# A change to a kernel

A Trainium2 kernel in Tile. Each change is traced through the code before it is run; then its result is given, and at the end why.

## The inputs

From the reference program:

~~~python
D_MODEL = 2048
BATCH = 1
SEQ = 512
DEPTH = 1
CHUNK = 64
GDN_HEAD_DIM = 128
GDN_WIDTH = D_MODEL // 2
GDN_HEADS = GDN_WIDTH // GDN_HEAD_DIM
SC_WIDTH = D_MODEL - GDN_WIDTH
GDN_CONV = 4
SC_CONV = 3
FFN_CONV = 3
N_MEM = 256
XATTN_HEADS = 4
XATTN_HEAD_DIM = D_MODEL // XATTN_HEADS
D_FF = ((8 * D_MODEL // 3 + 255) // 256) * 256
N_MIX_IN = 4 * GDN_WIDTH + 2 * GDN_HEADS + 3 * SC_WIDTH
EPS = 1e-6
kernel_name = 'hybrid_gdn_shortconv_memxattn_convffn'
_drawn_inputs = setup_inputs
def setup_inputs(seed: int = 0) -> dict:
    key = jax.random.key(seed)
    ks = jax.random.split(key, 24)
    L, D = DEPTH, D_MODEL
    out_scale = (3 * DEPTH) ** -0.5
    def normal(k, shape, std):
        return jax.random.normal(k, shape, jnp.float32) * std
    def gain(k, shape):
        return 1.0 + normal(k, shape, 0.02)
    dt = jnp.exp(jax.random.uniform(ks[6], (L, GDN_HEADS), jnp.float32,
                                    math.log(1e-3), math.log(1e-1)))
    return {
        'x': normal(ks[0], (BATCH, SEQ, D), 1.0),
        'mem': normal(ks[1], (BATCH, N_MEM, D), 1.0),
        'mix_norm': gain(ks[2], (L, D)),
        'w_mix_in': normal(ks[3], (L, D, N_MIX_IN), D ** -0.5),
        'gdn_conv': normal(ks[4], (L, GDN_CONV, 3 * GDN_WIDTH), GDN_CONV ** -0.5),
        'gdn_a_log': jnp.log(jax.random.uniform(ks[5], (L, GDN_HEADS), jnp.float32, 1.0, 16.0)),
        'gdn_dt_bias': dt + jnp.log(-jnp.expm1(-dt)),
        'gdn_out_norm': gain(ks[7], (L, GDN_HEAD_DIM)),
        'sc_conv': normal(ks[8], (L, SC_CONV, SC_WIDTH), SC_CONV ** -0.5),
        'w_mix_out': normal(ks[9], (L, D, D), D ** -0.5 * out_scale),
        'xattn_norm': gain(ks[10], (L, D)),
        'mem_norm': gain(ks[11], (L, D)),
        'w_xq': normal(ks[12], (L, D, D), D ** -0.5),
        'w_xk': normal(ks[13], (L, D, D), D ** -0.5),
        'w_xv': normal(ks[14], (L, D, D), D ** -0.5),
        'w_xo': normal(ks[15], (L, D, D), D ** -0.5 * out_scale),
        'ffn_norm': gain(ks[16], (L, D)),
        'w_ffn_up': normal(ks[17], (L, D, 2 * D_FF), D ** -0.5),
        'ffn_conv': normal(ks[18], (L, FFN_CONV, 2 * D_FF), FFN_CONV ** -0.5),
        'w_ffn_down': normal(ks[19], (L, D_FF, D), D_FF ** -0.5 * out_scale),
        'final_norm': gain(ks[20], (D,)),
    }
def setup_inputs(seed=0):
    import zlib
    import numpy as np
    out = dict(_drawn_inputs(seed))
    spreads = {}
    factors = {'mix_norm': 3.627,
     'gdn_out_norm': 24.706,
     'xattn_norm': 8.0,
     'mem_norm': 8.0,
     'ffn_norm': 21.286,
     'final_norm': 8.252}
    for name, (base, spread) in spreads.items():
        noise = np.random.default_rng([zlib.crc32(name.encode()), seed]).standard_normal(out[name].shape)
        drawn = base * np.exp(spread * noise) if base else spread * noise
        out[name] = __import__('jax').numpy.asarray(drawn.astype(out[name].dtype))
    for name, factor in factors.items():
        out[name] = (out[name] * factor).astype(out[name].dtype)
    return out
~~~

## The kernel

This version passes the check below.

~~~python
from contextlib import ExitStack
import numpy as np
import concourse.bass as bass
import concourse.tile as tile
from concourse import mybir
from concourse._compat import with_exitstack
F32 = mybir.dt.float32
F32R = mybir.dt.float32r
AF = mybir.ActivationFunctionType
ALU = mybir.AluOpType
AX = mybir.AxisListType
P = 128
S = 512
D = 2048
KT = D // P
H = 8
NMEM = 256
XH = 4
XD = D // XH
DFF = 5632
NF = DFF // P
FC = 4
EPS = 1e-6
NEG = -1.0e30
B = 32
NB = P // B
G = 8
CB = B // G
C_MIXN, C_XN, C_MEMN, C_FFNN, C_FINN = 0, 16, 32, 48, 64
C_GCONV = 80
C_SCONV = C_GCONV + 24 * 4
C_FCONV = C_SCONV + 8 * 3
C_GAIN = C_FCONV + 88 * 3
C_ALOG = C_GAIN + 1
C_DTB = C_ALOG + 8
NCOL = C_DTB + 8
M_ID, M_U, M_ADDU, M_STRU, M_BLK = range(5)
NMASK = 5
def masks():
    r = np.arange(P)
    row, col = r[:, None], r[None, :]
    out = np.zeros((P, NMASK, P), np.float32)
    out[:, M_ID] = row == col
    out[:, M_U] = row <= col
    out[:, M_ADDU] = np.where(row <= col, 0.0, NEG)
    out[:, M_STRU] = row < col
    out[:, M_BLK] = row // B == col // B
    return out
def identities():
    out = np.zeros((4 * NB, G, CB, B), np.float32)
    for c in range(B):
        out[:, c // CB, c % CB, c] = 1.0
    return out.reshape(P, CB, B)
@with_exitstack
def trunk(ctx: ExitStack, tc: tile.TileContext, g):
    nc = tc.nc
    cpool = ctx.enter_context(tc.tile_pool(name="cpool", bufs=1))
    tp = ctx.enter_context(tc.tile_pool(name="tp", bufs=66))
    wp = ctx.enter_context(tc.tile_pool(name="wp", bufs=4))
    sp = ctx.enter_context(tc.tile_pool(name="sp", bufs=2))
    psm = ctx.enter_context(tc.tile_pool(name="psm", bufs=3, space=bass.MemoryType.PSUM))
    psg = ctx.enter_context(tc.tile_pool(name="psg", bufs=5, space=bass.MemoryType.PSUM))
    dpool = ctx.enter_context(tc.tile_pool(name="dpool", bufs=1, space=bass.MemoryType.DRAM))
    wk_d = dpool.tile([KT, P, XH * NMEM], F32, tag="wk_d", name="wk_d")
    mo_d = dpool.tile([2 * XH, P, D], F32, tag="mo_d", name="mo_d")
    x1_d = dpool.tile([KT, P, S], F32, tag="x1_d", name="x1_d")
    nd_d = [dpool.tile([4, NB, B, B], F32, tag=f"nd_d{i}", name=f"nd_d{i}") for i in range(2)]
    xd_d = [dpool.tile([4, NB, B, B], F32, tag=f"xd_d{i}", name=f"xd_d{i}") for i in range(2)]
    y_d = dpool.tile([H, P, S], F32, tag="y_d", name="y_d")
    gc_d = dpool.tile([4, H, P], F32, tag="gc_d", name="gc_d")
    uid = [0]
    def nm(s):
        uid[0] += 1
        return f"{s}_{uid[0]}"
    def T(s, dt=F32):
        return tp.tile([P, S], dt, tag="t", name=nm(s))
    def PM(s="pm"):
        return psm.tile([P, S], F32, tag="pm", name=nm(s))
    def PG(s="pg"):
        return psg.tile([P, S], F32, tag="pg", name=nm(s))
    def v4(ap):
        return ap.rearrange("p (j c) -> p j c", j=4)
    def f(ap):
        return ap.bitcast(F32)
    def bc(ap, n):
        return ap.unsqueeze(2).broadcast_to([P, ap.shape[1], n])
    cols = cpool.tile([P, NCOL], F32, tag="cols", name="cols")
    nc.sync.dma_start(cols, g["cols"])
    mk = cpool.tile([P, NMASK, P], F32, tag="mk", name="mk")
    ones = cpool.tile([P, P], F32, tag="ones", name="ones")
    nc.vector.memset(ones, 1.0)
    def col(c, n=1):
        return cols[:, c : c + n]
    def mrep(i):
        return mk[:, i : i + 1, :].broadcast_to([P, 4, P])
    cst = cpool.tile([P, 4], F32, tag="cst", name="cst")
    nc.vector.memset(cst[:, 0:1], EPS)
    nc.scalar.copy(cst[:, 2:3], cst[:, 0:1])
    nc.vector.memset(cst[:, 1:2], 128.0 * EPS * 4.0 * EPS)
    hgain = cpool.tile([P, 1], F32, tag="hgain", name="hgain")
    nc.vector.tensor_scalar(hgain, col(C_GAIN), 0.5, None, op0=ALU.mult)
    def wpiece(src):
        st = wp.tile([P, 1024], F32, tag="wst", name=nm("wst"), bufs=3)
        shape = list(src.shape)
        stv = st
        if len(shape) == 3:
            stv = st.rearrange("p (a b) -> p a b", a=shape[1])
        nc.sync.dma_start(stv, src)
        hi = wp.tile([P, 1024], F32R, tag="whi", name=nm("whi"))
        lo = wp.tile([P, 1024], F32R, tag="wlo", name=nm("wlo"))
        nc.scalar.copy(hi, st)
        nc.vector.tensor_tensor(lo, st, f(hi), op=ALU.subtract)
        return hi, lo
    def split(t, s):
        th, tl = T(s + "h", F32R), T(s + "l", F32R)
        nc.scalar.copy(th, t)
        nc.vector.tensor_tensor(tl, t, f(th), op=ALU.subtract)
        return th, tl
    def mm3(ps, wh, wl, xh, xl, first, last):
        nc.tensor.matmul(ps, wh, xh, start=first, stop=False)
        nc.tensor.matmul(ps, wh, xl, start=False, stop=False)
        nc.tensor.matmul(ps, wl, xh, start=False, stop=last)
    def proj(src, xs, ps, kt=KT, per=8, ready=None):
        for i in range(kt // per):
            hi, lo = ready[i] if ready else wpiece(src(i))
            for k in range(per):
                kk = i * per + k
                xh, xl = xs[kk]
                mm3(ps, hi[:, k * P : (k + 1) * P], lo[:, k * P : (k + 1) * P], xh, xl, kk == 0, kk == kt - 1)
    clock = [0.0]
    chains = []
    def weave(chain, wait):
        chains.append([chain, clock[0] + wait])
    def tick(cost):
        clock[0] += cost
        for c in list(chains):
            if c[1] <= clock[0]:
                held = next(c[0], None)
                if held is None:
                    chains.remove(c)
                else:
                    clock[0] += held[0]
                    c[1] = clock[0] + held[1]
    tiles = []
    for h in range(H):
        tiles += [4 * h + t for t in range(4)]
    for i in range(8):
        tiles += [32 + t * 8 + i for t in (1, 2, 0)]
    order = [(t, i) for t in tiles for i in range(2)]
    ahead = []
    def wproj(ps, xs):
        for i in range(2):
            while order and len(ahead) < 2:
                ahead.append(wpiece(g["w_mix"][order.pop(0)]))
            hi, lo = ahead.pop(0)
            for k in range(8):
                kk = i * 8 + k
                mm3(ps, hi[:, k * P : (k + 1) * P], lo[:, k * P : (k + 1) * P], *xs[kk], kk == 0, kk == KT - 1)
                tick(0.65)
    def rsqrt(ms, ps, scale, bias):
        n = ms.shape[1]
        def tmp(s2):
            if n >= 256:
                return T(s2)[:, :n]
            return sp.tile([P, n], F32, tag=f"rs{n}{s2}", name=nm(s2))
        y = tmp("rsy")
        nc.scalar.activation(y, ps, AF.Ln, scale=scale, bias=bias)
        nc.scalar.activation(y, y, AF.Exp, scale=-0.5)
        t = tmp("rst")
        nc.vector.tensor_tensor(t, y, y, op=ALU.mult)
        nc.vector.scalar_tensor_tensor(t, t, -0.5, ms, op0=ALU.mult, op1=ALU.mult)
        nc.vector.scalar_tensor_tensor(y, t, 1.5, y, op0=ALU.add, op1=ALU.mult)
        return y
    def rstd(ps, ms):
        nc.vector.tensor_scalar(ms, ps, 1.0 / D, EPS, op0=ALU.mult, op1=ALU.add)
        return rsqrt(ms, ps, 1.0 / D, cst[:, 0:1])
    def rstd_rows(accs):
        n = accs[0].shape[1]
        ps = PM("psn")[:, :n]
        for i, acc in enumerate(accs):
            nc.tensor.matmul(ps, ones, acc, start=i == 0, stop=i == len(accs) - 1)
        return rstd(ps, T("ms")[:, :n])
    def add_squares(acc, x, first):
        if first:
            nc.scalar.activation(acc, x, AF.Square)
        else:
            sq = T("sq")[:, : x.shape[1]]
            nc.scalar.activation(sq, x, AF.Square)
            nc.gpsimd.tensor_tensor(acc, acc, sq, op=ALU.add)
    macc = cpool.tile([P, S], F32, tag="macc", name="macc")
    mws, m2s = [], []
    early = {}
    for i in range(KT // 2):
        m2 = T("mem")
        nc.scalar.dma_start(m2.rearrange("p (k m) -> p k m", k=2), g["mem"][2 * i : 2 * i + 2].rearrange("k p m -> p k m"))
        m2s.append(m2)
    with tc.manual_schedule(engines={mybir.EngineType.Activation, mybir.EngineType.DVE, mybir.EngineType.SP}):
        for i in range(KT // 2):
            if i in (0, 2):
                early[0, i // 2] = wpiece(g["w_xk"][0, i // 2])
            mh, ml = T("mwh", F32R), T("mwl", F32R)
            for k in range(2):
                sl = slice(k * NMEM, (k + 1) * NMEM)
                c = col(C_MEMN + 2 * i + k)
                nc.scalar.activation(mh[:, sl], m2s[i][:, sl], AF.Identity, scale=c)
                nc.vector.scalar_tensor_tensor(ml[:, sl], m2s[i][:, sl], c, f(mh)[:, sl], op0=ALU.mult, op1=ALU.subtract)
                mws.append((mh[:, sl], ml[:, sl]))
    rmem = cpool.tile([P, 2, NMEM], F32, tag="rmem", name="rmem")
    def mem_norm():
        for i in range(KT // 2):
            add_squares(macc, m2s[i], i == 0)
        rmem_t = rstd_rows([macc[:, :NMEM], macc[:, NMEM:]])
        for k in range(2):
            nc.vector.tensor_copy(rmem[:, k, :], rmem_t)
    def mem_proj(w, then=None):
        out = []
        for n2 in range(KT // 2):
            ps = PM("psk")
            for q in range(2):
                first = [early[0, i] for i in range(2)] if then and n2 == 0 and q == 0 else None
                proj(lambda i: w[2 * n2 + q, i], mws, ps[:, q * NMEM : (q + 1) * NMEM], ready=first)
            if then and n2 == 0:
                then()
            t = T("kt")
            nc.vector.tensor_tensor(t.rearrange("p (q m) -> p q m", q=2), ps.rearrange("p (q m) -> p q m", q=2), rmem, op=ALU.mult)
            th, tl = T("kth", F32R), T("ktl", F32R)
            nc.scalar.copy(th, t)
            nc.vector.tensor_tensor(tl, t, f(th), op=ALU.subtract)
            for q in range(2):
                out.append((th[:, q * NMEM : (q + 1) * NMEM], tl[:, q * NMEM : (q + 1) * NMEM]))
        return out
    kts = mem_proj(g["w_xk"], mem_norm)
    nc.sync.dma_start(mk, g["masks"])
    ident = mk[:, M_ID, :]
    idb = cpool.tile([P, CB, B], F32, tag="idb", name="idb")
    nc.sync.dma_start(idb, g["idb"])
    xacc = cpool.tile([P, S], F32, tag="xacc", name="xacc")
    xts = []
    for i in range(KT):
        xt = T("x0")
        nc.gpsimd.dma_start(xt, g["x"][i])
        add_squares(xacc, xt, i == 0)
        xts.append(xt)
        wkt = [T("wka"), T("wkb")]
        for q in range(2):
            hi, lo = wpiece(g["w_xq"][i, q])
            ps = PG("pswk")
            for hh in range(2):
                for k in range(4):
                    kk = (2 * q + hh) * 4 + k
                    kl = hh * 4 + k
                    mm3(ps[:, hh * NMEM : (hh + 1) * NMEM], hi[:, kl * P : (kl + 1) * P], lo[:, kl * P : (kl + 1) * P], kts[kk][0], kts[kk][1], k == 0, k == 3)
            nc.scalar.activation(wkt[q], ps, AF.Identity, scale=col(C_XN + i))
            nc.scalar.dma_start(wk_d[i][:, q * S : (q + 1) * S], wkt[q])
    vts = mem_proj(g["w_xv"])
    NG = 2 * H
    wba = T("wba")[:, : KT * NG].rearrange("p (k n) -> p k n", k=KT)
    nc.sync.dma_start(wba, g["w_ba"])
    wb = T("wbs", F32R).rearrange("p (k n) -> p k n", k=KT)
    nc.scalar.copy(wb[:, :, 0:NG], wba)
    nc.vector.tensor_tensor(wb[:, :, NG:], wba, f(wb[:, :, 0:NG]), op=ALU.subtract)
    r0 = rstd_rows([xacc])
    hs = []
    for hd in range(XH):
        for ng in range(4):
            while len(hs) < min(KT, (hd * 4 + ng + 1) * KT // 13 + 1):
                i = len(hs)
                nc.vector.scalar_tensor_tensor(xts[i], xts[i], col(C_MIXN + i), r0, op0=ALU.mult, op1=ALU.mult)
                hs.append(split(xts[i], "h"))
            pss = [PG("psmo") for _ in range(2)]
            for q in range(2):
                hi, lo = wpiece(g["w_xo"][hd, ng, q])
                for mt in range(2):
                    for k in range(2):
                        kk = q * 2 + k
                        vh, vl = vts[hd * 4 + kk]
                        msl = slice(mt * P, (mt + 1) * P)
                        wsl = slice(k * S, (k + 1) * S)
                        nc.tensor.matmul(pss[mt], vh[:, msl], hi[:, wsl], start=kk == 0, stop=False)
                        nc.tensor.matmul(pss[mt], vh[:, msl], lo[:, wsl], start=False, stop=False)
                        nc.tensor.matmul(pss[mt], vl[:, msl], hi[:, wsl], start=False, stop=kk == 3)
            for mt in range(2):
                mt_t = T("mo")
                nc.scalar.copy(mt_t, pss[mt])
                nc.scalar.dma_start(mo_d[2 * hd + mt][:, ng * S : (ng + 1) * S], mt_t)
    def C32(s):
        return cpool.tile([P, 4, H], F32, tag=s, name=s)
    def rep4(ap):
        return ap.unsqueeze(1).broadcast_to([P, 4, H])
    beta, gr, tmp1 = C32("beta"), C32("gr"), C32("tmp1")
    gc, gl, kd, egl = C32("gc"), C32("gl"), C32("kd"), C32("egl")
    def gates(ps):
        rows = T("rows")[: 4 * H]
        nc.scalar.copy(rows, ps[: 4 * H])
        yield 0, 1.5
        pst = PG("psbt")
        for j in range(4):
            nc.tensor.transpose(pst[:, j * 4 * H : (j + 1) * 4 * H], rows[:, j * P : (j + 1) * P], ident[: 4 * H, : 4 * H])
        bat2 = cpool.tile([P, 4, 4 * H], F32, tag="bat2", name="bat2")
        nc.vector.tensor_copy(bat2, pst[:, : 16 * H].rearrange("p (j n) -> p j n", j=4))
        bat = cpool.tile([P, 4, 2 * H], F32, tag="bat", name="bat")
        nc.vector.tensor_tensor(bat, bat2[:, :, : 2 * H], bat2[:, :, 2 * H :], op=ALU.add)
        nc.scalar.activation(beta, bat[:, :, 0:8], AF.Exp, scale=-1.0)
        nc.vector.tensor_scalar(beta, beta, 1.0, None, op0=ALU.add)
        nc.vector.reciprocal(beta, beta)
        nc.vector.tensor_tensor(gr, bat[:, :, 8:16], rep4(col(C_DTB, 8)), op=ALU.add)
        nc.vector.scalar_tensor_tensor(tmp1, gr, -1.0, gr, op0=ALU.mult, op1=ALU.max)
        nc.scalar.activation(tmp1, tmp1, AF.Exp, scale=-1.0)
        nc.scalar.activation(tmp1, tmp1, AF.Ln, bias=1.0)
        nc.vector.scalar_tensor_tensor(gr, gr, 0.0, tmp1, op0=ALU.max, op1=ALU.add)
        na = cpool.tile([P, H], F32, tag="na", name="na")
        nc.scalar.activation(na, col(C_ALOG, 8), AF.Exp)
        nc.vector.scalar_tensor_tensor(gr, gr, -1.0, rep4(na), op0=ALU.mult, op1=ALU.mult)
        yield 0.9, 8.0
        psc = PG("psgc")
        gr2 = gr.rearrange("p j h -> p (j h)")
        nc.tensor.matmul(psc[:, 0:32], mk[:, M_U, :], gr2, start=True, stop=True)
        nc.tensor.matmul(psc[:, 32:64], ones, gr2, start=True, stop=True)
        nc.vector.tensor_copy(gc.rearrange("p j h -> p (j h)"), psc[:, 0:32])
        nc.vector.tensor_copy(gl.rearrange("p j h -> p (j h)"), psc[:, 32:64])
        nc.vector.tensor_tensor(kd, gl, gc, op=ALU.subtract)
        nc.scalar.activation(kd, kd, AF.Exp)
        nc.scalar.activation(egl, gl, AF.Exp)
        yield 0.9, 1.5
        psg_t = PG("psgt")
        nc.tensor.transpose(psg_t[0:32, 0:P], gc.rearrange("p j h -> p (j h)"), ident)
        gct = cpool.tile([32, P], F32, tag="gct", name="gct")
        nc.scalar.copy(gct, psg_t[0:32, 0:P])
        nc.gpsimd.dma_start(gc_d.rearrange("j h c -> (j h) c"), gct)
        yield 0.2, 0
    psba = PM("psba")
    for k in range(KT):
        nc.tensor.matmul(psba[: 2 * NG], wb[:, k], hs[k][0], start=k == 0, stop=False)
        nc.tensor.matmul(psba[:NG], wb[:, k, 0:NG], hs[k][1], start=False, stop=k == KT - 1)
    weave(gates(psba), 0)
    def conv(ps, acc, c, taps):
        nc.scalar.activation(acc, ps, AF.Identity, scale=col(c + taps - 1))
        for i in range(1, taps):
            nc.vector.scalar_tensor_tensor(acc[:, i:], ps[:, : S - i], col(c + taps - 1 - i), acc[:, i:], op0=ALU.mult, op1=ALU.add)
    ys = [None] * KT
    def qkvz(h):
        out = []
        for t in range(3):
            ps = PM("psq")
            wproj(ps, hs)
            acc = T("cv")
            conv(ps, acc, C_GCONV + (t * 8 + h) * 4, 4)
            th = T("th")
            nc.scalar.activation(th, acc, AF.Tanh, scale=0.5)
            nc.vector.scalar_tensor_tensor(acc, th, 1.0, acc, op0=ALU.add, op1=ALU.mult)
            out.append(acc)
        z = T("z")
        weave(delta(h, *out, z), 6.0)
        ps = PM("psz")
        wproj(ps, hs)
        nc.scalar.activation(z, ps, AF.Tanh, scale=0.5)
        nc.vector.scalar_tensor_tensor(z, z, 1.0, ps, op0=ALU.add, op1=ALU.mult)
    def four(ps, lhs, rhs):
        for j in range(4):
            nc.tensor.matmul(v4(ps)[:, j], lhs(j), rhs(j), start=True, stop=True)
    def delta(h, q, k, v, z):
        q4, k4, v4_ = v4(q), v4(k), v4(v)
        gb = T("gb")
        nc.gpsimd.dma_start(v4(gb), gc_d[:, h, :].unsqueeze(0).broadcast_to([P, 4, P]))
        dt = T("dt")
        for j in range(4):
            nc.vector.scalar_tensor_tensor(v4(dt)[:, j], v4(gb)[:, j], gc[:, j, h : h + 1], mk[:, M_ADDU, :], op0=ALU.subtract, op1=ALU.add)
        nc.scalar.activation(dt, dt, AF.Exp)
        qd, ke = T("qd"), gb
        nc.scalar.activation(ke, gb, AF.Exp)
        nc.gpsimd.tensor_tensor(qd, ke, q, op=ALU.mult)
        nc.gpsimd.tensor_tensor(ke, ke, k, op=ALU.mult)
        dts = T("dts")
        nc.gpsimd.tensor_tensor(v4(dts), v4(dt), mrep(M_STRU), op=ALU.mult)
        pst = PG("pskt")
        for j in range(4):
            nc.tensor.transpose(v4(pst)[:, j], k4[:, j], ident)
        yield 0.5, 0
        ss = sp.tile([P, 4], F32, tag="ss", name=nm("ss"))
        junk = T("junk")
        for j in range(4):
            nc.scalar.activation(v4(junk)[:, j], v4(pst)[:, j], AF.Square, accum_out=ss[:, j : j + 1])
        nc.vector.tensor_scalar(ss, ss, 4.0 * EPS, None, op0=ALU.add)
        bk = sp.tile([P, 4], F32, tag="bk", name=nm("bk"))
        nc.vector.reciprocal(bk, ss)
        nc.vector.tensor_tensor(bk, bk, beta[:, :, h], op=ALU.mult)
        nk = sp.tile([P, 4], F32, tag="nk", name=nm("nk"))
        nc.scalar.activation(nk, ss, AF.Ln, scale=0.25)
        nc.scalar.activation(nk, nk, AF.Exp, scale=0.5)
        kx = T("kx")
        nc.vector.tensor_tensor(v4(kx), v4(pst), bc(kd[:, :, h], P), op=ALU.mult)
        psk = PG("pskk")
        four(psk, lambda j: k4[:, j], lambda j: k4[:, j])
        yield 0.9, 0
        nt = T("nt")
        for j in range(4):
            nc.vector.scalar_tensor_tensor(v4(nt)[:, j], v4(psk)[:, j], bk[:, j : j + 1], v4(dts)[:, j], op0=ALU.mult, op1=ALU.mult)
        psq = PG("pskq")
        four(psq, lambda j: k4[:, j], lambda j: q4[:, j])
        nc.vector.tensor_tensor(dt, psq, dt, op=ALU.mult)
        at = dt
        yield 0.9, 0
        psv = PG("psvt")
        for j in range(4):
            nc.tensor.transpose(v4(psv)[:, j], v4_[:, j], ident)
        nc.vector.tensor_tensor(v4(v), v4(psv), bc(nk, P), op=ALU.mult)
        yield 0.5, 2.5
        nd = T("nd")
        nc.vector.tensor_tensor(v4(nd), v4(nt), mrep(M_BLK), op=ALU.mult)
        ndc = T("ndc")[:, : 4 * B].rearrange("p (j c) -> p j c", j=4)
        nc.vector.tensor_reduce(ndc, v4(nd).rearrange("p j (b c) -> p j c b", c=B), axis=AX.X, op=ALU.add)
        nc.sync.dma_start(nd_d[h % 2].rearrange("j b r c -> (b r) j c"), ndc)
        ab = []
        for i in range(2):
            t = T("ab")
            src = nd_d[h % 2][:, :, i * B // 2 : (i + 1) * B // 2, :].rearrange("j b r c -> (j b) (r c)")
            nc.sync.dma_start(t, src.unsqueeze(1).broadcast_to([4 * NB, G, B * B // 2]))
            ab.append(t.rearrange("p (r c) -> p r c", c=B))
        x = T("xb")[:, : CB * B].rearrange("p (c r) -> p c r", c=CB)
        nc.gpsimd.tensor_copy(x, idb)
        tm = T("tm")
        yield 0, 12.0
        for m in range(B - 1):
            r = B - 1 - m
            t = tm[:, : r * CB].rearrange("p (c i) -> p c i", c=CB)
            am = ab[m // (B // 2)][:, m % (B // 2), m + 1 :].unsqueeze(1).broadcast_to([P, CB, r])
            nc.vector.tensor_tensor(t, am, x[:, :, m : m + 1].broadcast_to([P, CB, r]), op=ALU.mult)
            nc.vector.tensor_tensor(x[:, :, m + 1 :], x[:, :, m + 1 :], t, op=ALU.subtract)
            if m % 3 == 2:
                yield 0, 2.5
        nc.sync.dma_start(xd_d[h % 2].rearrange("j b (g c) r -> (j b g) c r", g=G), x)
        xd = T("xd")[:, : 4 * B].rearrange("p (j r) -> p j r", j=4)
        nc.sync.dma_start(xd, xd_d[h % 2].rearrange("j b c r -> (b c) j r"))
        pt = T("pt")
        blk = mk[:, M_BLK, :].rearrange("p (b c) -> p b c", c=B).unsqueeze(1).broadcast_to([P, 4, NB, B])
        nc.vector.tensor_tensor(v4(pt).rearrange("p j (b c) -> p j b c", c=B), xd.unsqueeze(2).broadcast_to([P, 4, NB, B]), blk, op=ALU.mult)
        yield 0, 9.0
        psa = PG("psa")
        for j in range(4):
            nc.tensor.transpose(v4(psa)[:, j], v4(pt)[:, j], ident)
        bt = T("bt")
        nc.scalar.copy(bt, psa)
        yield 0.5, 1.2
        for s in (32, 64):
            pairs = [(slice(2 * i * s, (2 * i + 1) * s), slice((2 * i + 1) * s, (2 * i + 2) * s)) for i in range(P // (2 * s))]
            ps1 = PG("ps1")
            ww = T("ww")
            for ev, od in pairs:
                for j in range(4):
                    nc.tensor.matmul(v4(ps1)[od, j, ev], v4(nt)[ev, j, od], v4(bt)[ev, j, ev], start=True, stop=True)
                nc.scalar.copy(v4(ww)[od, :, ev], v4(ps1)[od, :, ev])
            yield 0.5, 1.2
            ps2 = PG("ps2")
            for ev, od in pairs:
                for j in range(4):
                    nc.tensor.matmul(v4(ps2)[ev, j, od], v4(ww)[od, j, ev], v4(pt)[od, j, od], start=True, stop=True)
            if s == 32:
                ev, od = pairs[0]
                for j in range(4):
                    nc.tensor.matmul(v4(ps2)[od, j, ev], v4(pt)[od, j, od], v4(ww)[od, j, ev], start=True, stop=True)
                nc.vector.tensor_tensor(v4(bt)[od, :, ev], v4(bt)[od, :, ev], v4(ps2)[od, :, ev], op=ALU.subtract)
            for ev, od in pairs:
                nc.vector.tensor_tensor(v4(pt)[ev, :, od], v4(pt)[ev, :, od], v4(ps2)[ev, :, od], op=ALU.subtract)
            yield 0.7, 1.5
        pso = PG("pso")
        st = None
        for j in range(4):
            r = v4(v)[:, j]
            if j:
                pr = PG("pr")
                nc.tensor.matmul(pr[:, :P], v4(ke)[:, j], st, start=True, stop=True)
                nc.vector.tensor_tensor(r, r, pr[:, :P], op=ALU.subtract)
                yield 0.3, 1.0
            pv = PG("pv")
            nc.tensor.matmul(pv[:, :P], v4(pt)[:, j], r, start=True, stop=True)
            vn = sp.tile([P, P], F32, tag="vn", name=nm("vn"))
            nc.scalar.activation(vn, pv[:, :P], AF.Identity, scale=bk[:, j : j + 1])
            yield 0.3, 1.2
            if j:
                nc.tensor.matmul(v4(pso)[:, j], st, v4(qd)[:, j], start=True, stop=False)
            nc.tensor.matmul(v4(pso)[:, j], vn, v4(at)[:, j], start=j == 0, stop=True)
            if j < 3:
                pss = PG("pss")
                nc.tensor.matmul(pss[:, :P], v4(kx)[:, j], vn, start=True, stop=True)
                sn = sp.tile([P, P], F32, tag="st", name=nm("st"))
                if j:
                    nc.vector.scalar_tensor_tensor(sn, st, egl[:, j, h : h + 1], pss[:, :P], op0=ALU.mult, op1=ALU.add)
                else:
                    nc.vector.tensor_copy(sn, pss[:, :P])
                st = sn
            yield 0.6, 1.2
        s1 = T("s1")
        nc.scalar.activation(q, q, AF.Square, scale=0.128)
        nc.scalar.activation(s1, pso, AF.Square)
        nc.gpsimd.tensor_tensor(s1, s1, q, op=ALU.add)
        yield 0, 3.0
        psn = PG("psn")
        nc.tensor.matmul(psn, ones, s1, start=True, stop=True)
        nc.scalar.activation(s1, psn, AF.Ln, bias=cst[:, 1:2], scale=1.0 / P)
        nc.scalar.activation(s1, s1, AF.Exp, scale=-0.5)
        y = T("y")
        nc.vector.scalar_tensor_tensor(y, pso, hgain, s1, op0=ALU.mult, op1=ALU.mult)
        nc.gpsimd.tensor_tensor(y, y, z, op=ALU.mult)
        nc.sync.dma_start(y_d[h], y)
        yield 0.9, 0
    for h in range(H):
        qkvz(h)
    for i in range(8):
        for t in (1, 2, 0):
            ps = PM("pssc")
            wproj(ps, hs)
            if t == 1:
                cg = T("cg")
                nc.scalar.copy(cg, ps)
            elif t == 2:
                nc.vector.tensor_tensor(cg, ps, cg, op=ALU.mult)
                y = T("ysc")
                c = C_SCONV + 3 * i
                nc.scalar.activation(y, cg, AF.Identity, scale=col(c + 2))
                for a in (1, 2):
                    nc.vector.scalar_tensor_tensor(y[:, a:], cg[:, : S - a], col(c + 2 - a), y[:, a:], op0=ALU.mult, op1=ALU.add)
            else:
                nc.vector.tensor_tensor(y, ps, y, op=ALU.mult)
        ys[8 + i] = y
    while chains:
        tick(1.0)
    for h in range(H):
        ys[h] = T("yg")
        nc.sync.dma_start(ys[h], y_d[h])
    yp = [split(y, "yp") for y in ys]
    acc1 = cpool.tile([P, S], F32, tag="macc", name="acc1")
    x1p = []
    for n in range(KT):
        ps = PM("psx1")
        proj(lambda i: g["w_mo"][n, i], yp, ps)
        x0 = T("x0r")
        nc.sync.dma_start(x0, g["x"][n])
        nc.vector.tensor_tensor(x0, ps, x0, op=ALU.add)
        nc.sync.dma_start(x1_d[n], x0)
        add_squares(acc1, x0, n == 0)
        x1p.append(split(x0, "x1"))
    rs1 = cpool.tile([P, 4], F32, tag="rs1", name="rs1")
    nrs = cpool.tile([P, 4], F32, tag="nrs", name="nrs")
    def att_norm():
        psr = PG("psr")
        for j in range(4):
            nc.tensor.matmul(psr[:, j : j + 1], acc1[:, j * P : (j + 1) * P], ones[:, 0:1], start=True, stop=True)
        ms4 = cpool.tile([P, 4], F32, tag="ms4", name="ms4")
        nc.vector.tensor_scalar(rs1, rstd(psr[:, 0:4], ms4), XD**-0.5, None, op0=ALU.mult)
        nc.vector.tensor_scalar(nrs, rs1, -1.0, None, op0=ALU.mult)
    pth = [T("pth", F32R) for _ in range(8)]
    ptl = [T("ptl", F32R) for _ in range(8)]
    probs = []
    def turn():
        while probs:
            j, gq, pr = probs.pop(0)
            pt4 = PG("ppt")
            for a in range(4):
                nc.tensor.transpose(v4(pt4)[:, a], v4(pr)[:, a], ident)
            for a in range(4):
                dst = slice(j * P, (j + 1) * P)
                nc.scalar.copy(pth[4 * gq + a][:, dst], v4(pt4)[:, a])
                nc.vector.tensor_tensor(ptl[4 * gq + a][:, dst], v4(pt4)[:, a], f(pth[4 * gq + a])[:, dst], op=ALU.subtract)
    for half in range(2):
        for gq in range(2):
            pss = [(PG if gq else PM)("pss") for _ in range(2)]
            for kp in range(KT // 2):
                hi, lo = wpiece(wk_d[2 * kp : 2 * kp + 2, :, gq * S : (gq + 1) * S].rearrange("k p m -> p k m"))
                for tq in range(2):
                    tsl = slice((2 * half + tq) * P, (2 * half + tq + 1) * P)
                    for k in range(2):
                        kk = 2 * kp + k
                        xh, xl = x1p[kk]
                        wsl = slice(k * S, (k + 1) * S)
                        nc.tensor.matmul(pss[tq], xh[:, tsl], hi[:, wsl], start=kk == 0, stop=False)
                        nc.tensor.matmul(pss[tq], xh[:, tsl], lo[:, wsl], start=False, stop=False)
                        nc.tensor.matmul(pss[tq], xl[:, tsl], hi[:, wsl], start=False, stop=kk == KT - 1)
            turn()
            if half == 0 and gq == 0:
                att_norm()
            for tq in range(2):
                j = 2 * half + tq
                s3 = pss[tq].rearrange("p (h m) -> p h m", h=2)
                mx = sp.tile([P, 2], F32, tag="mx", name=nm("mx"))
                nc.vector.tensor_reduce(mx, s3, axis=AX.X, op=ALU.max)
                nc.vector.tensor_scalar(mx, mx, nrs[:, j : j + 1], None, op0=ALU.mult)
                pr = T("pr")
                p3 = pr.rearrange("p (h m) -> p h m", h=2)
                sm = sp.tile([P, 2], F32, tag="sm", name=nm("sm"))
                for hh in range(2):
                    nc.scalar.activation(p3[:, hh], s3[:, hh], AF.Exp, bias=mx[:, hh : hh + 1], scale=rs1[:, j : j + 1], accum_out=sm[:, hh : hh + 1])
                nc.vector.reciprocal(sm, sm)
                nc.vector.tensor_tensor(p3, p3, bc(sm, NMEM), op=ALU.mult)
                probs.append((j, gq, pr))
    pp = list(zip(pth, ptl))
    acc2 = cpool.tile([P, S], F32, tag="xacc", name="acc2")
    x2, x2p = [], []
    x2s = []
    def out_proj(n, part):
        if part == 0:
            x2s.append((PM("psx2"), *wpiece(mo_d[:, :, n * P : (n + 1) * P].rearrange("k p n -> p k n"))))
        ps, hi, lo = x2s[n]
        for k in range(4 * part, 4 * part + 4):
            mm3(ps, hi[:, k * P : (k + 1) * P], lo[:, k * P : (k + 1) * P], *pp[k], k == 0, k == 7)
    for n in range(2):
        out_proj(n, 0)
    turn()
    for n in range(KT):
        if n >= 2:
            out_proj(n, 0)
        out_proj(n, 1)
        ps = x2s[n][0]
        x1 = T("x2")
        nc.sync.dma_start(x1, x1_d[n])
        nc.vector.tensor_tensor(x1, ps, x1, op=ALU.add)
        add_squares(acc2, x1, n == 0)
        th, tl = T("x2h", F32R), T("x2l", F32R)
        c = col(C_FFNN + n)
        nc.scalar.activation(th, x1, AF.Identity, scale=c)
        nc.vector.scalar_tensor_tensor(tl, x1, c, f(th), op0=ALU.mult, op1=ALU.subtract)
        x2.append(x1)
        x2p.append((th, tl))
    r2 = []
    acc3 = cpool.tile([P, S], F32, tag="macc", name="acc3")
    def ffn_up(c):
        out = []
        for i in range(FC * c, FC * c + FC):
            us = []
            for t in (i, NF + i):
                ps = PM("psu")
                proj(lambda i2: g["w_up"][t, i2], x2p, ps)
                if not r2:
                    r2.append(rstd_rows([acc2]))
                u = T("u")
                nc.vector.tensor_tensor(u, ps, r2[0], op=ALU.mult)
                cv = T("ucv")
                cc = C_FCONV + 3 * t
                nc.scalar.activation(cv, u, AF.Identity, scale=col(cc + 2))
                for a in (1, 2):
                    nc.vector.scalar_tensor_tensor(cv[:, a:], u[:, : S - a], col(cc + 2 - a), cv[:, a:], op0=ALU.mult, op1=ALU.add)
                us.append(cv)
            nc.scalar.activation(us[0], us[0], AF.Silu)
            nc.vector.tensor_tensor(us[0], us[0], us[1], op=ALU.mult)
            out.append(split(us[0], "hd"))
        return out
    def ffn_down(c, hid):
        for n2 in range(KT // 2):
            hi, lo = wpiece(g["w_dn"][c, n2])
            for q in range(2):
                n = 2 * n2 + q
                ps = PG("psd")
                for k in range(FC):
                    o = k * 2 * P + q * P
                    mm3(ps, hi[:, o : o + P], lo[:, o : o + P], hid[k][0], hid[k][1], k == 0, k == FC - 1)
                nc.vector.tensor_tensor(x2[n], ps, x2[n], op=ALU.add)
    def ffn_down_last(c, hid):
        S2 = S // 2
        for half in range(2):
            ts = slice(half * S2, (half + 1) * S2)
            for n2 in range(KT // 2):
                hi, lo = wpiece(g["w_dn"][c, n2])
                for q in range(2):
                    n = 2 * n2 + q
                    ps = PG("psd")[:, :S2]
                    for k in range(FC):
                        o = k * 2 * P + q * P
                        mm3(ps, hi[:, o : o + P], lo[:, o : o + P], hid[k][0][:, ts], hid[k][1][:, ts], k == 0, k == FC - 1)
                    xn = x2[n][:, ts]
                    nc.vector.tensor_tensor(xn, ps, xn, op=ALU.add)
                    if n == KT - 1:
                        last = T("sq")[:, :S2]
                        nc.scalar.activation(last, xn, AF.Square)
                    else:
                        add_squares(acc3[:, ts], xn, n == 0)
            r3 = rstd_rows([acc3[:, ts], last])
            if half == 0:
                nc.scalar.activation(cst[:, 3:4], r3[:, 0:1], AF.Ln)
            for n in range(KT):
                if n % 2 == 0:
                    o2 = T("o")
                o = o2[:, (n % 2) * S2 : (n % 2 + 1) * S2]
                xn = x2[n][:, ts]
                c2 = col(C_FINN + n)
                if n in (1, 4, 7, 9, 12, 14):
                    nc.scalar.activation(xn, xn, AF.Identity, scale=c2)
                    nc.gpsimd.tensor_tensor(o, xn, r3, op=ALU.mult)
                else:
                    nc.vector.scalar_tensor_tensor(o, xn, c2, r3, op0=ALU.mult, op1=ALU.mult)
                if n % 2:
                    nc.sync.dma_start(g["out"][n - 1 : n + 1, :, ts].rearrange("k p s -> p k s"), o2.rearrange("p (k s) -> p k s", k=2))
    prev = None
    for c in range(NF // FC):
        hid = ffn_up(c)
        if prev is not None:
            ffn_down(c - 1, prev)
        prev = hid
    ffn_down_last(NF // FC - 1, prev)
def kernel(**inputs):
    import concourse.bacc as bacc
    from concourse.bass_utils import run_bass_kernel_spmd
    a = {k: np.asarray(v) for k, v in inputs.items()}
    W = 1024
    def tiles(w):
        n = w.shape[1] // P
        return np.ascontiguousarray(w.reshape(2, 8, P, n, P).transpose(3, 0, 2, 1, 4)).reshape(n, 2, P, 1024)
    wm = a["w_mix_in"][0]
    order = []
    for h in range(H):
        for t in range(4):
            order.append(wm[:, t * W + h * P : t * W + (h + 1) * P])
    order.append(wm[:, 4 * W + 2 * H :])
    w_mix = tiles(np.concatenate(order, axis=1))
    def vec(v):
        return v.reshape(-1, P).T
    def taps(w):
        return w.reshape(w.shape[0], -1, P).transpose(2, 1, 0).reshape(P, -1)
    cols = np.concatenate(
        [vec(a["mix_norm"][0]), vec(a["xattn_norm"][0]), vec(a["mem_norm"][0]), vec(a["ffn_norm"][0]), vec(a["final_norm"]),
         taps(a["gdn_conv"][0]), taps(a["sc_conv"][0]), taps(a["ffn_conv"][0]), vec(a["gdn_out_norm"][0]),
         np.broadcast_to(a["gdn_a_log"][0], (P, H)), np.broadcast_to(a["gdn_dt_bias"][0], (P, H))], axis=1)
    arrays = {
        "x": np.ascontiguousarray(a["x"][0].T).reshape(KT, P, S),
        "mem": np.ascontiguousarray(a["mem"][0].T).reshape(KT, P, NMEM),
        "cols": np.ascontiguousarray(cols),
        "masks": masks(),
        "idb": identities(),
        "w_mix": w_mix,
        "w_ba": np.ascontiguousarray(wm[:, 4 * W : 4 * W + 2 * H].reshape(KT, P, 2 * H).transpose(1, 0, 2)),
        "w_mo": tiles(a["w_mix_out"][0]),
        "w_xk": tiles(a["w_xk"][0]),
        "w_xv": tiles(a["w_xv"][0]),
        "w_xq": np.ascontiguousarray(a["w_xq"][0].reshape(KT, P, 2, 8, P).transpose(0, 2, 4, 3, 1)).reshape(KT, 2, P, 1024),
        "w_xo": np.ascontiguousarray(a["w_xo"][0].reshape(XH, 2, 2, P, 4, S).transpose(0, 4, 1, 3, 2, 5)).reshape(XH, 4, 2, P, 1024),
        "w_up": tiles(a["w_ffn_up"][0]),
        "w_dn": np.ascontiguousarray(a["w_ffn_down"][0].reshape(NF // FC, FC, P, KT // 2, 2 * P).transpose(0, 3, 2, 1, 4)).reshape(NF // FC, KT // 2, P, 1024),
    }
    nc = bacc.Bacc("TRN2", target_bir_lowering=False, num_devices=1)
    g = {n: nc.dram_tensor(f"in_{n}", v.shape, F32, kind="ExternalInput").ap() for n, v in arrays.items()}
    g["out"] = nc.dram_tensor("out_x", (KT, P, S), F32, kind="ExternalOutput").ap()
    with tile.TileContext(nc) as tc:
        trunk(tc, g)
    r = run_bass_kernel_spmd(nc, [{f"in_{n}": v for n, v in arrays.items()}], core_ids=[0])
    out = r.results[0]["out_x"]
    return np.ascontiguousarray(out.reshape(D, S).T).reshape(1, S, D)
~~~

## The check

Each version is built for the chip and then run in the instruction-level simulator with its race detector on. The run must end, and the outputs must be finite and agree with the reference within bounds. A version can fail by a data race, a semaphore race, a deadlock, NaN or inf, wrong values, a read of memory that it has not written, or a refusal by the build. The simulator fills memory that was never written with NaN and refuses most reads of bytes that still belong to an earlier tile. Tile gives a tile its slot at its first write; tiles of one tag take their slots in the order in which the code first writes them, while other ready work may be reordered; a deadlock over slots is found when the kernel is built. The race detector takes semaphore waits and drains, with what follows from them, as order. Queue order serves between TensorE's matmuls and transposes, except in the row-tile case below; on another engine it does not order a compute instruction's write after an earlier compute instruction's read, whatever the distance. It also counts as data races, when nothing orders them, two engines on one PSUM bank and 32-partition quadrant, reads included; two matmuls from different row tiles of one tiling mode into one bank and quadrant; and two Pool instructions in which different Q7 cores both read or both write the same 16 partitions, the cores being counted from each operand's start partition. A wait on an engine's compute instruction covers its earlier compute instructions. Most reads of SBUF or PSUM bytes last written under another tensor's name are refused, padding included.

## Change 1, to the kernel above

~~~diff
--- before.py
+++ after.py
@@ -22,6 +22,7 @@
 FC = 4
 EPS = 1e-6
 NEG = -1.0e30
+WST = 3
 B = 32
 NB = P // B
 G = 8
@@ -85,7 +86,7 @@
     def bc(ap, n):
         return ap.unsqueeze(2).broadcast_to([P, ap.shape[1], n])
     cols = cpool.tile([P, NCOL], F32, tag="cols", name="cols")
-    nc.sync.dma_start(cols, g["cols"])
+    nc.sync.dma_start(cols[:, :C_FFNN], g["cols"][:, :C_FFNN])
     mk = cpool.tile([P, NMASK, P], F32, tag="mk", name="mk")
     ones = cpool.tile([P, P], F32, tag="ones", name="ones")
     nc.vector.memset(ones, 1.0)
@@ -97,10 +98,8 @@
     nc.vector.memset(cst[:, 0:1], EPS)
     nc.scalar.copy(cst[:, 2:3], cst[:, 0:1])
     nc.vector.memset(cst[:, 1:2], 128.0 * EPS * 4.0 * EPS)
-    hgain = cpool.tile([P, 1], F32, tag="hgain", name="hgain")
-    nc.vector.tensor_scalar(hgain, col(C_GAIN), 0.5, None, op0=ALU.mult)
     def wpiece(src):
-        st = wp.tile([P, 1024], F32, tag="wst", name=nm("wst"), bufs=3)
+        st = wp.tile([P, 1024], F32, tag="wst", name=nm("wst"), bufs=WST)
         shape = list(src.shape)
         stv = st
         if len(shape) == 3:
@@ -188,51 +187,97 @@
             nc.scalar.activation(sq, x, AF.Square)
             nc.gpsimd.tensor_tensor(acc, acc, sq, op=ALU.add)
     macc = cpool.tile([P, S], F32, tag="macc", name="macc")
-    mws, m2s = [], []
+    mws = []
+    m2s = [T("mem") for _ in range(KT // 2)]
+    def load_mem(i):
+        nc.sync.dma_start(m2s[i].rearrange("p (k m) -> p k m", k=2), g["mem"][2 * i : 2 * i + 2].rearrange("k p m -> p k m"))
+    def raw_piece(src):
+        t = wp.tile([P, 1024], F32, tag="wst", name=nm("wst"), bufs=WST)
+        nc.sync.dma_start(t, src)
+        return t
+    def parts(t):
+        hi = wp.tile([P, 1024], F32R, tag="whi", name=nm("whi"))
+        lo = wp.tile([P, 1024], F32R, tag="wlo", name=nm("wlo"))
+        nc.scalar.copy(hi, t)
+        nc.vector.tensor_tensor(lo, t, f(hi), op=ALU.subtract)
+        return hi, lo
+    def mem_parts(i):
+        mh, ml = T("mwh", F32R), T("mwl", F32R)
+        for k in range(2):
+            sl = slice(k * NMEM, (k + 1) * NMEM)
+            c = col(C_MEMN + 2 * i + k)
+            nc.scalar.activation(mh[:, sl], m2s[i][:, sl], AF.Identity, scale=c)
+            nc.vector.scalar_tensor_tensor(ml[:, sl], m2s[i][:, sl], c, f(mh)[:, sl], op0=ALU.mult, op1=ALU.subtract)
+            mws.append((mh[:, sl], ml[:, sl]))
     early = {}
-    for i in range(KT // 2):
-        m2 = T("mem")
-        nc.scalar.dma_start(m2.rearrange("p (k m) -> p k m", k=2), g["mem"][2 * i : 2 * i + 2].rearrange("k p m -> p k m"))
-        m2s.append(m2)
     with tc.manual_schedule(engines={mybir.EngineType.Activation, mybir.EngineType.DVE, mybir.EngineType.SP}):
-        for i in range(KT // 2):
-            if i in (0, 2):
-                early[0, i // 2] = wpiece(g["w_xk"][0, i // 2])
-            mh, ml = T("mwh", F32R), T("mwl", F32R)
-            for k in range(2):
-                sl = slice(k * NMEM, (k + 1) * NMEM)
-                c = col(C_MEMN + 2 * i + k)
-                nc.scalar.activation(mh[:, sl], m2s[i][:, sl], AF.Identity, scale=c)
-                nc.vector.scalar_tensor_tensor(ml[:, sl], m2s[i][:, sl], c, f(mh)[:, sl], op0=ALU.mult, op1=ALU.subtract)
-                mws.append((mh[:, sl], ml[:, sl]))
+        load_mem(0)
+        e0 = raw_piece(g["w_xk"][0, 0])
+        e1 = raw_piece(g["w_xk"][1, 0])
+        for i in (1, 2, 3):
+            load_mem(i)
+        e2 = raw_piece(g["w_xk"][0, 1])
+        e3 = raw_piece(g["w_xk"][1, 1])
+        for i in (4, 5, 6, 7):
+            load_mem(i)
+        nc.sync.dma_start(cols[:, C_FFNN:], g["cols"][:, C_FFNN:])
+        early[0, 0] = parts(e0)
+        mem_parts(0)
+        early[1, 0] = parts(e1)
+        for i in (1, 2, 3):
+            mem_parts(i)
+        early[0, 1] = parts(e2)
+        mem_parts(4)
+        early[1, 1] = parts(e3)
+        for i in (5, 6, 7):
+            mem_parts(i)
+        add_squares(macc, m2s[0], True)
+    hgain = cpool.tile([P, 1], F32, tag="hgain", name="hgain")
+    nc.vector.tensor_scalar(hgain, col(C_GAIN), 0.5, None, op0=ALU.mult)
     rmem = cpool.tile([P, 2, NMEM], F32, tag="rmem", name="rmem")
     def mem_norm():
-        for i in range(KT // 2):
-            add_squares(macc, m2s[i], i == 0)
         rmem_t = rstd_rows([macc[:, :NMEM], macc[:, NMEM:]])
         for k in range(2):
             nc.vector.tensor_copy(rmem[:, k, :], rmem_t)
-    def mem_proj(w, then=None):
-        out = []
+    def mem_proj(w, begin=False):
+        out, held = [], []
         for n2 in range(KT // 2):
-            ps = PM("psk")
-            for q in range(2):
-                first = [early[0, i] for i in range(2)] if then and n2 == 0 and q == 0 else None
-                proj(lambda i: w[2 * n2 + q, i], mws, ps[:, q * NMEM : (q + 1) * NMEM], ready=first)
-            if then and n2 == 0:
-                then()
-            t = T("kt")
-            nc.vector.tensor_tensor(t.rearrange("p (q m) -> p q m", q=2), ps.rearrange("p (q m) -> p q m", q=2), rmem, op=ALU.mult)
-            th, tl = T("kth", F32R), T("ktl", F32R)
-            nc.scalar.copy(th, t)
-            nc.vector.tensor_tensor(tl, t, f(th), op=ALU.subtract)
-            for q in range(2):
-                out.append((th[:, q * NMEM : (q + 1) * NMEM], tl[:, q * NMEM : (q + 1) * NMEM]))
+            if begin and n2 == 0:
+                ps = [PG("psk")[:, :NMEM] for _ in range(2)]
+                for i in range(2):
+                    for k in range(8):
+                        for q in range(2):
+                            hi, lo = early[q, i]
+                            mm3(ps[q], hi[:, k * P : (k + 1) * P], lo[:, k * P : (k + 1) * P], *mws[8 * i + k], i == 0 and k == 0, i == 1 and k == 7)
+                for i in range(1, KT // 2):
+                    add_squares(macc, m2s[i], False)
+            else:
+                bank = (PG if begin else PM)("psk")
+                ps = [bank[:, q * NMEM : (q + 1) * NMEM] for q in range(2)]
+                for q in range(2):
+                    proj(lambda i: w[2 * n2 + q, i], mws, ps[q])
+            held.append(ps)
+            if begin and n2 < 2:
+                continue
+            if begin and n2 == 2:
+                mem_norm()
+            for ps in held:
+                t = T("kt")
+                for q in range(2):
+                    nc.vector.tensor_tensor(t[:, q * NMEM : (q + 1) * NMEM], ps[q], rmem[:, q], op=ALU.mult)
+                th, tl = T("kth", F32R), T("ktl", F32R)
+                nc.scalar.copy(th, t)
+                nc.vector.tensor_tensor(tl, t, f(th), op=ALU.subtract)
+                for q in range(2):
+                    out.append((th[:, q * NMEM : (q + 1) * NMEM], tl[:, q * NMEM : (q + 1) * NMEM]))
+            held = []
         return out
-    kts = mem_proj(g["w_xk"], mem_norm)
+    kts = mem_proj(g["w_xk"], True)
+    nc.vector.tensor_copy(mk[:, 0, 0:1], f(kts[0][0])[:, 0:1])
     nc.sync.dma_start(mk, g["masks"])
     ident = mk[:, M_ID, :]
     idb = cpool.tile([P, CB, B], F32, tag="idb", name="idb")
+    nc.vector.tensor_copy(idb[:, 0, 0:1], f(kts[0][0])[:, 0:1])
     nc.sync.dma_start(idb, g["idb"])
     xacc = cpool.tile([P, S], F32, tag="xacc", name="xacc")
     xts = []
~~~

### Trace

1. Hunks in order.
 - `WST = 3` names the `bufs` count of tag `wst`.
 - The `cols` load splits at `C_FFNN` = 48.
 - `hgain` moves below the manual block.
 - `wpiece` takes `bufs=WST`.
 - `mem` tiles (tag `t`) are declared up front and loaded from SP instead of ACT.
 - `raw_piece` and `parts` split `wpiece` in two, on tags `wst`, `whi` and `wlo`; four early pieces replace two.
 - `add_squares` of `m2s[0]` enters the manual block; the other seven go into `mem_proj`.
 - `mem_proj` with `begin` uses PG banks and holds three results before `mem_norm`.
 - The multiply by `rmem` becomes two half-width instructions.
 - One-column copies into `mk` and `idb` precede their DMAs.

2. The `cols` split. The first DMA writes columns 0 to 47 and the second, inside the block, writes 48 to 480. `mem_parts` reads `C_MEMN + 2 * i + k`, from 32 to 47, so the first piece covers it. `hgain` reads `col(C_GAIN)`, with C_GAIN = 80 + 96 + 24 + 264 = 464. That lies in the second piece, and `hgain` now stands after that DMA in the code, so Tile records a read after a write. Every other column from 48 up is read later still. All 481 columns are written under the name `cols`. This closes.

3. Slots of `wst`: four pieces, three buffers. SP order is mem0, e0, e1, mem1 to mem3, e2, e3, mem4 to mem7, then `cols`. The first three pieces take all the slots. Does the write of e3 wait for something that waits for e3? It needs one of the earlier pieces to be released. e0 is read by two instructions, both in `early[0, 0] = parts(e0)`: the ACT copy and the DVE subtract.
 Those two are the first ACT and DVE instructions of the block. They need only the data of e0 and first slots of `whi` and `wlo`, which are free. So e0 is released without SP advancing, and e3 follows.

4. The same question through tag `t`, whose first writes keep code order. mem0 to mem7 are written before `mwh` of `mem_parts(0)`, so mwh0 stands behind mem7, which stands behind e3 on SP, which stands behind `parts(e0)`. If `mem_parts(0)` preceded `parts(e0)` on ACT there would be a cycle: mwh0, mem7, e3, e0, `parts(e0)`. The line `early[0, 0] = parts(e0)` comes before `mem_parts(0)`, so the chain ends there. e3 needs no second release, since one freed slot suffices.
 `manual_schedule` takes a set of engines; the steps above hold if it fixes each engine's own order. A single order across all three would put e3 ahead of its release. The printed lines do not show its implementation, so this remains a small open risk and not a finding.

5. `whi` and `wlo`: four buffers each, four early pairs. All are live until the n2 = 0 matmuls. Nothing in the manual block asks for a fifth. The fifth comes from `wpiece` in n2 = 1; its release depends on matmuls reading `early` and `mws`, all produced inside the block. ACT and DVE have passed the block's producers by then, so no cycle forms. The next three `wst` tiles wait only for `parts(e1)` to `parts(e3)`, also inside the block.

6. Indices of the first projection. e0 to e3 hold `w_xk[0,0]`, `[1,0]`, `[0,1]`, `[1,1]`, stored as `early[0,0]`, `[1,0]`, `[0,1]`, `[1,1]`. The use is `early[q, i]` against the old `w[2 * n2 + q, i]` at n2 = 0, which agrees. `mem_parts` runs for 0, then 1 to 3, then 4, then 5 to 7, so `mws` keeps its order, two entries per call, 16 in all. First trip: `mws[0]`, start at i = 0, k = 0. Middle trip: i = 1, k = 0 uses `mws[8]`, with no start. Last: `mws[15]`, stop.

7. PSUM groups. For n2 = 0 the loop interleaves q = 0 and q = 1. The Trainium skill's PSUM page states that a `first_mm` clears the written bits of the whole bank on the quadrants that the matmul writes, so two open groups that both start in one bank and quadrant would lose a partial sum. Here `PG("psk")[:, :NMEM] for _ in range(2)` gives two tiles, each a full 2 KiB bank, so the clears do not meet. For n2 = 1 and above the two halves share a bank, but `proj` for q = 0 has finished before q = 1 starts. Clearing bits leaves the data of the finished half. The unwritten halves of the first two banks are never read.

8. Bank count and held results. `held` has n2 = 0 (two banks), n2 = 1 and n2 = 2: four of five PG banks. n2 = 3 takes the fifth. `mem_norm` takes a PM bank, so it waits for no held PG bank. The reads that free PG need `rmem`, which needs `macc`, the `ones` matmul and DVE work. None of these needs a later PG tile. The code places `mem_norm()` before the n2 = 3 allocation, so no slot cycle arises. After n2 = 2, `held = []`, and later trips hold one entry; `out` grows in n2 order to 16. With `begin` false, each trip processes its own entry at once.

9. The sum of squares. `add_squares(macc, m2s[0], True)` writes all 512 columns of `macc`. Trips 1 to 7 add the others with GpSimd, SBUF only, each core on its own partitions. `mem_norm` stands after them in the code, so its matmul reads the complete sum. `hgain`, `rmem` and `macc` keep their own tags in `cpool`.

10. The multiply. `t[:, q * NMEM : (q + 1) * NMEM]`, `ps[q]` and `rmem[:, q]` are each [128, 256]. Only `ps[q]` is in PSUM, so VectorE's limit of one PSUM tensor input is kept. Both halves of `t` are written before `nc.scalar.copy(th, t)` reads it. The values equal the old ones.

11. Copies into `mk` and `idb`. Each writes one fp32 column per partition from a written, finite tile; `f(...)` views F32R as F32. The whole-tile DMA that follows overwrites the column, and Tile orders the two writes with a semaphore. No line reads `mk` or `idb` earlier. The copy only delays the DMA until the first key tile exists. The masks therefore arrive intact, and well before the first read, which is tracked as a dependency anyway.

12. Space. No pool gains a buffer and no new `cpool` tag appears, so the total is unchanged. In tag `t`, 8 `mem` and 16 `mwh`/`mwl` tiles with a few of `sq`, `kt`, `kth` and `ktl` stay well under 66 until the keys accumulate, as the 32 tiles of `mws` and `kts` are the lasting ones.

13. Weighing. The riskiest new access is the DMA of e3 into a slot still held by e0 while SP keeps a fixed order. It is closed by `early[0, 0] = parts(e0)` being first on ACT and DVE. The interleaved groups close through separate banks, and the split `cols` through the moved `hgain`. What remains is the unseen detail of the manual schedule across engines. The forecast is a pass.

Verdict before the run: it passes the check (chance of passing: 83 in 100).

### Result

The version passed the check. It also gave the right result on a Trainium2 chip.

## Why change 1 passed

A near version read memory that it had not written, or went out of bounds:

~~~text
RuntimeError: Attempt to read data for sbuf tensor cols_84 (id: 6) accessed memory that's uninitialized
~~~

From that version to this one:

~~~diff
--- before.py
+++ after.py
@@ -99,6 +99,4 @@
     nc.scalar.copy(cst[:, 2:3], cst[:, 0:1])
     nc.vector.memset(cst[:, 1:2], 128.0 * EPS * 4.0 * EPS)
-    hgain = cpool.tile([P, 1], F32, tag="hgain", name="hgain")
-    nc.vector.tensor_scalar(hgain, col(C_GAIN), 0.5, None, op0=ALU.mult)
     def wpiece(src):
         st = wp.tile([P, 1024], F32, tag="wst", name=nm("wst"), bufs=WST)
@@ -234,4 +232,7 @@
         for i in (5, 6, 7):
             mem_parts(i)
+        add_squares(macc, m2s[0], True)
+    hgain = cpool.tile([P, 1], F32, tag="hgain", name="hgain")
+    nc.vector.tensor_scalar(hgain, col(C_GAIN), 0.5, None, op0=ALU.mult)
     rmem = cpool.tile([P, 2, NMEM], F32, tag="rmem", name="rmem")
     def mem_norm():
@@ -249,6 +250,6 @@
                             hi, lo = early[q, i]
                             mm3(ps[q], hi[:, k * P : (k + 1) * P], lo[:, k * P : (k + 1) * P], *mws[8 * i + k], i == 0 and k == 0, i == 1 and k == 7)
-                for i in range(KT // 2):
-                    add_squares(macc, m2s[i], i == 0)
+                for i in range(1, KT // 2):
+                    add_squares(macc, m2s[i], False)
             else:
                 bank = (PG if begin else PM)("psk")
~~~

The easiest place to break was the split load of `cols`. The early DMA now fills only `cols[:, :C_FFNN]`, columns 0 to 47; columns 48 to 480 arrive with `nc.sync.dma_start(cols[:, C_FFNN:], g["cols"][:, C_FFNN:])` inside the manual block. `hgain` reads `col(C_GAIN)`, column 80 + 96 + 24 + 264 = 464.

The near version kept `nc.vector.tensor_scalar(hgain, col(C_GAIN), 0.5, None, op0=ALU.mult)` at its old place, ahead of the second DMA in the code. Tile derives a read-after-write dependency only from a write that the code has already issued, so nothing made that read wait for column 464. Its message names `cols_84` as uninitialized. It names no instruction, but of the lines that differ only the `hgain` lines touch `cols`.

This version places `hgain` after the block, so the read waits for the DMA. The earlier reads, `col(C_MEMN + 2 * i + k)`, use columns 32 to 47 of the first piece. In the kernel before the change, one DMA wrote all of `cols` before `hgain`, which protected the old position. The move of the first square into the block touches `macc`, not `cols`.

The trace in hindsight. The forecast was right. Step 2 decided it: it placed column 464 in the second piece and closed on the moved `hgain`, which is the fault the near version shows. Recounted: columns 0 to 47 and 48 to 480, 481 in all; four of five PG banks held before `mem_norm`; 32 lasting tiles. Step 13 ranked the slot of e3 above the split, while the near run shows the split was where a version actually failed. Step 4 rested on the unprinted `manual_schedule`; the pass settles that this build finds no slot cycle there. The chip result confirms the values.

To carry over. When one load is split and part of it is moved later, compute the column of every read of that tile and check that each read stands in the code after the DMA that writes its column.
